# A change to a kernel

A Trainium2 kernel in raw Bass. Each change is traced through the code before it is run; then its result is given, and at the end why.

## The inputs

From the reference program:

~~~python
D_MODEL = 1024
BATCH = 1
SEQ = 1024
DEPTH = 1
MLA_HEADS = 8
MLA_NOPE = 64
MLA_ROPE = 32
MLA_V = 64
MLA_QK = MLA_NOPE + MLA_ROPE
MLA_Q_RANK = 256
MLA_KV_RANK = 128
RET_HEADS = 4
RET_DK = 64
RET_DV = 128
CHUNK = 128
Q_BLOCK = 128
D_FF = 4 * D_MODEL
ROPE_BASE = 10000.0
EPS = 1e-5
MLA_WIDTH = MLA_HEADS * MLA_V
RET_WIDTH = RET_HEADS * RET_DV
MIX_WIDTH = MLA_WIDTH + RET_WIDTH
ALPHA = (2.0 * DEPTH) ** 0.25
BETA = (8.0 * DEPTH) ** -0.25
IN_SPLITS = (MLA_Q_RANK, MLA_KV_RANK, MLA_ROPE,
             RET_HEADS * RET_DK, RET_HEADS * RET_DK, RET_WIDTH, RET_WIDTH)
IN_WIDTH = sum(IN_SPLITS)
IN_OFFSETS = tuple(int(v) for v in np.cumsum(IN_SPLITS)[:-1])
DEPTH_2 = 2
GRID_W = 64
CTX_LEN = 256
EPS_2 = 1e-6
A_WIDTH = D_MODEL // 2
A_CONV_W = 31
B_GROUPS = 4
B_WIDTH = D_MODEL // 2
B_GROUP_DIM = B_WIDTH // B_GROUPS
C_WIDTH = D_MODEL // 2
C_CONV_W = 3
HEAD_DIM = 64
N_Q_HEADS = (D_MODEL // 2) // HEAD_DIM
N_KV_HEADS = max(N_Q_HEADS // 4, 1)
WINDOW = 128
def setup_inputs(seed=0):
    out = dict(first_inputs(seed))
    for name, value in second_inputs(seed + 1).items():
        if name != "x":
            out[name + "_2"] = value
    return out
def setup_inputs(seed=0):
    import zlib
    import numpy as np
    out = dict(_drawn_inputs(seed))
    spreads = {}
    factors = {'ln_in_b': 2.671,
     'b_ada': 5.873,
     'mla_q_norm': 8.0,
     'w_uq': 7.744,
     'mla_kv_norm': 8.0,
     'ret_gn_g': 8.0,
     'ret_gn_b': 8.0,
     'ln1_b': 2.723,
     'ln2_b': 2.805,
     'ctx_2': 44.679,
     'c_ctx_2': 3.06,
     'e_norm_2': 8.0,
     'e_b_mod_2': 5.225,
     'e_a_conv_b_2': 8.0,
     'e_a_ln_g_2': 8.0,
     'e_a_ln_b_2': 8.0,
     'e_a_pw_b_2': 8.0,
     'o_norm_2': 7.707,
     'o_b_mod_2': 3.638,
     'o_sink_2': 8.0,
     'final_norm_2': 24.638}
    for name, (base, spread) in spreads.items():
        noise = np.random.default_rng([zlib.crc32(name.encode()), seed]).standard_normal(out[name].shape)
        drawn = base * np.exp(spread * noise) if base else spread * noise
        out[name] = __import__('jax').numpy.asarray(drawn.astype(out[name].dtype))
    for name, factor in factors.items():
        out[name] = (out[name] * factor).astype(out[name].dtype)
    return out
~~~

## The kernel

This version passes the check below. Parts that the changes do not touch are left out, as marked.

~~~python
from contextlib import ExitStack
import concourse.bass as bass
import numpy as np
from concourse import mybir
F32 = mybir.dt.float32
F32R = mybir.dt.float32r
BF16 = mybir.dt.bfloat16
I32 = mybir.dt.int32
ALU = mybir.AluOpType
ACT = mybir.ActivationFunctionType
AX = mybir.AxisListType
P = 128
D = 1024
KT = D // P
SEQ = 1024
CTX = 256
# ... lines 17 to 109 left out
def build_program(nc, A, out):
    ctx = ExitStack()
    with ctx:
# ... lines 113 to 117 left out
        def S(name):
            mine = named.setdefault(current[0], {})
            if name not in mine:
                mine[name] = banks_of_signals[current[0] % 2][len(mine)]
            return mine[name]
        def whole(name):
            return ctx.enter_context(nc.semaphore(name))
# ... lines 125 to 129 left out
        RAW = [at(f"RAW{s}", [P, KT, P], F32, 32 * kb + 4 * kb * s) for s in range(2)]
        WH = [at(f"WH{s}", [P, KT, P], F32R, 40 * kb + 4 * kb * s) for s in range(2)]
        WL = [at(f"WL{s}", [P, KT, P], F32R, 48 * kb + 4 * kb * s) for s in range(2)]
# ... lines 133 to 143 left out
        MODE = keep("MODE", [P, 24, 2], F32)
# ... lines 145 to 170 left out
        raw_loaded = [whole(f"raw_loaded{s}") for s in range(2)]
        raw_used = [whole(f"raw_used{s}") for s in range(2)]
        w_split = [whole(f"w_split{s}") for s in range(2)]
        unit_done = [whole(f"unit_done{s}") for s in range(2)]
        unit_freed = [whole(f"unit_freed{s}") for s in range(2)]
        left = {k: whole(f"stages_left_by_{k}") for k in ("act", "pe", "dve")}
        w_high = whole("w_high")
        vec_loaded = [whole(f"vec_loaded{s}") for s in range(2)]
        vec_used = [whole(f"vec_used{s}") for s in range(2)]
        vec_count = [0]
        mla_split, mla_values = whole("mla_split"), whole("mla_values")
        x_spilled, x_back = whole("x_spilled"), whole("x_back")
        SPILL = nc.dram_tensor("x_spill", (P, KT, SEQ), F32, kind="Internal").ap()
        split_begun = whole("split_begun")
        q_half = whole("q_half")
        moved = whole("moved")
# ... lines 187 to 190 left out
        def stage(name, progs, raw=None, units=0, dmas=(), per_unit=1):
            n_raw = sum(2 * n for n, _ in raw or [])
            stages.append(dict(name=name, progs=progs, raw=raw or [], r0=count["raw"], u0=count["unit"],
                               units=units, per_unit=per_unit, dmas=list(dmas), dma_end=count["dma"] + 16 * len(dmas)))
            count["raw"] += n_raw
            count["unit"] += units
            count["dma"] += 16 * len(dmas)
        def info(name):
            return next(s for s in stages if s["name"] == name)
        def cols(w, c0):
            return lambda s, i: w[:, bass.ds(c0 + i * 256 + s * P, P)].rearrange("(k p) n -> p k n", p=P)
        def load_unit(sp, r2, s, src, view):
            need(sp, raw_used[s], r2)
            sp.dma_start(view, src).then_inc(raw_loaded[s], 16)
        def split_unit(pool, s, r2, u2):
            pool.wait_ge(raw_loaded[s], r2 * 16 + 16)
            need(pool, unit_done[s], u2)
            pool.sem_inc(split_begun, 1)
            pool.tensor_scalar(WH[s][:], RAW[s][:], 1.0, 0.0, ALU.mult, ALU.add).then_inc(w_high, 1)
            pool.wait_ge(w_high, u2 * 2 + s + 1)
            need(pool, w_split[s], u2)
            pool.tensor_tensor(WL[s][:], RAW[s][:], WH[s][:].bitcast(F32), ALU.subtract).then_inc(w_split[s], 1)
            pool.wait_ge(w_split[s], u2 + 1)
            pool.sem_inc(raw_used[s], 1)
        def split_one(pool, r, U, k):
            raw, hi, lo = RAW[r % 2][:, 0:k, :], WH[U % 2][:, 0:k, :], WL[U % 2][:, 0:k, :]
            pool.wait_ge(raw_loaded[r % 2], (r // 2) * 16 + 16)
            need(pool, unit_done[U % 2], U // 2)
            pool.tensor_scalar(hi, raw, 1.0, 0.0, ALU.mult, ALU.add).then_inc(w_high, 1)
            pool.wait_ge(w_high, U + 1)
            need(pool, w_split[U % 2], U // 2)
            pool.tensor_tensor(lo, raw, hi.bitcast(F32), ALU.subtract).then_inc(w_split[U % 2], 1)
            pool.wait_ge(w_split[U % 2], U // 2 + 1)
            pool.sem_inc(raw_used[r % 2], 1)
        def split_pairs(pool, r0, u0, n_pairs, per_unit):
            turns(pool, n_pairs, lambda i: [split_unit(pool, s, i * per_unit + r0 // 2, i + u0 // 2)
                                            for s in range(2)])
        def gemm_unit(pe, s, u2, T, acts, order=range(KT), ready=None, side=None):
# ... lines 229 to 231 left out
            pe.wait_ge(w_split[s], u2 + 1)
            need(pe, unit_freed[s], u2)
            for j, k in enumerate(order):
                if ready and k in ready:
                    pe.wait_ge(*ready[k])
                for part, i in ((WH, 0), (WH, 1), (WL, 0)):
                    first, last = j == 0 and part is WH and i == 0, j == KT - 1 and part is WL
# ... lines 239 to 241 left out
                    if side:
                        m = pe.matmul(M[s][:, 0:CTX], part[s][:, k, :], side[i][:, k, :], start=first, stop=last)
            m.then_inc(unit_done[s], 1)
        def lead_in(name, T, signal, tiles=range(KT), freed=None, side=None):
            def first_unit(pe):
                ready = {k: (S(signal), i + 1) for i, k in enumerate(tiles)}
                if freed:
                    pe.wait_ge(S(freed[0]), freed[1])
                gemm_unit(pe, 0, info(name)["u0"] // 2, T, (HH, HL),
                          [k for k in range(KT) if k not in ready] + list(tiles), ready, side)
            return first_unit
        def gemm_pairs(pe, u0, n_pairs, T, acts, led=False, side=None):
            def pair(i):
                for s in range(2):
                    if not (led and isinstance(i, int) and s == 0):
                        gemm_unit(pe, s, i + u0 // 2, T, acts, side=side)
# ... lines 258 to 266 left out
        def unit_ready(eng, U):
            eng.wait_ge(unit_done[U % 2], U // 2 + 1)
        MOD_COL = 1000
        class Modulation:
# ... lines 271 to 283 left out
            def rows(self, dve, q):
# ... lines 285 to 299 left out
                dve.sem_inc(vec_used[g % 2], 1)
                if k == KT - 1:
                    dve.sem_inc(S("mod_part"), 1)
# ... lines 303 to 327 left out
        def h_act(act, tag, ready, T, src, scale, shift, high=HH):
            for f in range(KT):
# ... lines 330 to 335 left out
                act.activation(high[:, f, :T], T32[f % 2][:, :T], ACT.Copy).then_inc(S(tag + "_hi"), 1)
        def h_low(dve, tag, f, T, high=HH, low=HL):
            dve.wait_ge(S(tag + "_hi"), f + 1)
            dve.tensor_tensor(low[:, f, :T], T32[f % 2][:, :T], high[:, f, :T].bitcast(F32),
                              ALU.subtract).then_inc(S(tag + "_lo"), 1)
# ... lines 341 to 345 left out
        def start_sp(sp, r0):
# ... lines 347 to 351 left out
        def start_dve(dve):
            dve.memset(ONES[:], 1.0).then_inc(S("ones"), 1)
            dve.wait_ge(moved, info("start")["dma_end"])
# ... lines 355 to 367 left out
            for t in range(NT):
                dve.tensor_scalar(XT[:, t, :], XT[:, t, :], MV[:, t, 0:1], RS[:, t:t + 1], ALU.subtract,
# ... lines 370 to 402 left out
        def start_act(act):
            act.wait_ge(moved, info("start")["dma_end"])
# ... lines 405 to 440 left out
        stage("start", dict(act=start_act, pe=start_pe, dve=start_dve, pool=start_pool, sp_free=start_sp), raw=[(0, None)],
# ... lines 442 to 475 left out
        def win_dve(dve):
            u0 = info("win")["u0"]
            for j in range(16):
                for q in (2 * j, 2 * j + 1):
                    WMOD.rows(dve, q)
                if j < 12:
                    unit_ready(dve, u0 + j)
# ... lines 483 to 492 left out
        def win_act(act):
            u0 = info("win")["u0"]
            act.dma_start(POSI[:], A["positions"].broadcast_to([P, SEQ])).then_inc(S("pos_in"), 16)
            for j in range(12, 16):
                unit_ready(act, u0 + j)
# ... lines 498 to 502 left out
        def win_pe(pe):
            u0 = info("win")["u0"]
            for j in range(16):
                if j:
                    gemm_unit(pe, j % 2, (u0 + j) // 2, SEQ, (HH, HL))
# ... lines 508 to 510 left out
        def win_sp(sp, r0):
            for j in range(4):
                load_unit(sp, (r0 + j) // 2, j % 2, win_unit(j), RAW[j % 2][:])
            gate(sp, current[0])
            for j in range(16):
                if 2 <= j < 10:
                    sp.dma_start(SPILL[:, j - 2, :], X[:, j - 2, :]).then_inc(x_spilled, 16)
                if j >= 4:
                    load_unit(sp, (r0 + j) // 2, j % 2, win_unit(j), RAW[j % 2][:])
# ... lines 520 to 523 left out
        def win_pool(pool):
            r0, u0 = info("win")["r0"], info("win")["u0"]
            for j in range(16):
                split_one(pool, r0 + j, u0 + j, KT)
        stage("win", dict(lead=lead_in("win", SEQ, "li_lo"), act=win_act, pe=win_pe, dve=win_dve, sp_free=win_sp,
# ... lines 529 to 567 left out
        stage("trig", dict(act=trig_act, pe=trig_pe, dve=trig_dve),
# ... lines 569 to 593 left out
        def rpre_pe(pe):
            pe.wait_ge(moved, info("trig")["dma_end"])
# ... lines 596 to 617 left out
        def rpre_act(act):
            for j in range(2):
                act.wait_ge(S("rk_tr"), j + 1)
                for hh in range(2):
                    act.activation(KZ[:, :, j * P + 64 * hh:j * P + 64 * hh + 64],
                                   M[j][:].rearrange("p (t n) -> p t n", n=P)[:, :, 64 * hh:64 * hh + 64],
                                   ACT.Copy, scale=vec("zeta", 2 * j + hh)).then_inc(S("kz"), 1)
        stage("rpre", dict(act=rpre_act, pe=rpre_pe, dve=rpre_dve))
# ... lines 626 to 660 left out
        def ret_dve(dve):
# ... lines 662 to 697 left out
            for h in range(RET_HEADS):
                for c in range(NT):
                    o = VT[:, c, h * P:(h + 1) * P]
                    q = 4 * c + h
                    dve.tensor_scalar(o, o, MV[:, q, 0:1], RS[:, q:q + 1], ALU.subtract, ALU.mult)\
                       .then_inc(S("ret_n"), 1)
            for h in range(RET_HEADS):
# ... lines 705 to 707 left out
                dve.tensor_tensor(HL[:, 4 + h, :], RG[:, h, :], HH[:, 4 + h, :].bitcast(F32),
                                  ALU.subtract).then_inc(S("ret_lo"), 1)
        T32R = [Z(f"T32R{s}", [P, SEQ], F32, 80 + 4 * s) for s in range(2)]
        def ret_act(act):
            for c in range(NT):
                act.wait_ge(S("ret_o"), c + 1)
                act.activation(VT[:, c, :].rearrange("q (p o n) -> q o p n", p=2, o=2),
                               M[c % 2][:].rearrange("q (o p n) -> q o p n", o=2, n=P)[:, :, 0:2, :], ACT.Copy)\
# ... lines 716 to 718 left out
            for h in range(RET_HEADS):
# ... lines 720 to 725 left out
                act.activation(HH[:, 4 + h, :], RG[:, h, :], ACT.Copy).then_inc(S("ret_hi"), 1)
# ... lines 727 to 746 left out
        def ret_pool(pool):
            pool.wait_ge(moved, info("ret")["dma_end"])
# ... lines 749 to 768 left out
            for n, ((hi, lo), src) in enumerate(parts):
                pool.wait_ge(mla_split, n + 2)
                pool.tensor_tensor(lo, src, hi.bitcast(F32), ALU.subtract).then_inc(mla_split, 1)
        N_SPLIT = 2 + 2 * 9
        stage("ret", dict(act=ret_act, pe=ret_turn_pe, dve=ret_dve, pool=ret_pool),
              dmas=[(WUQ[:], A["w_uq"].rearrange("(k p) n -> p k n", p=P)), (WUKV[:], A["w_ukv"])])
        SCALE_M = MLA_QK ** -0.5
        causal, before = MASKS[:, P:2 * P], MASKS[:, 2 * P:3 * P]
# ... lines 777 to 794 left out
        def mla_pe(pe):
# ... lines 796 to 885 left out
            def spread(j):
                take()
                if j == 0:
                    pe.wait_ge(moved, info("mla")["dma_end"])
# ... lines 890 to 954 left out
        def mla_act(act):
            def high(tiles, j, src, done):
                for odd in range(2):
                    act.activation(tiles[(2 * j + odd) % 4][0:NOPE, :], src[64 * odd:64 * odd + 64, :], ACT.Copy)\
# ... lines 959 to 965 left out
            def v_high(j):
# ... lines 967 to 971 left out
                act.activation(VP[:].rearrange("p t (a n) -> p t a n", a=3)[:, :, 0:3:2, :],
                               M[1][:].rearrange("p (t a n) -> p t a n", a=2, n=64), ACT.Copy).then_inc(S("ml_vhi"), 1)
                act.wait_ge(S("ml_vhi"), j + 1)
                act.sem_inc(S("ml_free"), 1)
            def rope_high(r):
                act.wait_ge(S("ml_rot"), 3 * r + 3)
                act.activation(QR[r][0][:], QROT[:], ACT.Copy).then_inc(S("ml_qrh"), 1)
            def put_row(h, c):
                act.wait_ge(S("ml_row"), 2 * h + (1 if c else 2))
                act.activation(QHT[h % 4][96:97, 512 * c:512 * c + 512], M[1][0:1, 0:512], ACT.Copy, scale=-1.0)\
                   .then_inc(S("ml_qrow"), 1)
                act.wait_ge(S("ml_qrow"), 2 * h + (1 if c else 2))
                act.sem_inc(S("ml_free"), 1)
            def chunk(h, c):
# ... lines 986 to 1001 left out
                act.activation(NUM[j][64 * odd:64 * odd + 64, q], G[1][64 * odd:64 * odd + 64, q], ACT.Copy)\
                   .then_inc(S("ml_numer"), 1)
                p = 64 * odd + 32 * c
                act.activation(DEN[j % 2][p:p + 1, :], G[1][64 - 64 * odd:65 - 64 * odd, q], ACT.Copy)\
# ... lines 1006 to 1009 left out
                act.sem_inc(S("ml_num"), 1)
            def out_high(j):
                act.wait_ge(S("ml_norm"), j + 1)
                act.activation(HH[:, j, :], NUM[j][:], ACT.Copy).then_inc(S("ml_outh"), 1)
# ... lines 1014 to 1052 left out
        def mla_dve(dve):
            def low(tiles, highs, j, src, ready, done):
                for odd in range(2):
                    b = (2 * j + odd) % 4
                    dve.wait_ge(ready, 2 * j + odd + 1)
                    dve.tensor_tensor(tiles[b][0:NOPE, :], src[64 * odd:64 * odd + 64, :],
                                      highs[b][0:NOPE, :].bitcast(F32), ALU.subtract).then_inc(done, 1)
                if j:
                    dve.wait_ge(done, 2 * j + 2)
                    dve.sem_inc(S("ml_free"), 1)
# ... lines 1063 to 1066 left out
            def rope_plain(r):
# ... lines 1068 to 1072 left out
                dve.sem_inc(S("ml_free"), 1)
            def rope_swapped(r):
# ... lines 1075 to 1077 left out
                if r:
                    dve.sem_inc(S("ml_free"), 1)
                dve.tensor_tensor(QROT[:], QROT[:], QTMP[:], ALU.add).then_inc(S("ml_rot"), 1)
            def rope_low(r):
                dve.wait_ge(S("ml_qrh"), r + 1)
                dve.tensor_tensor(QR[r][1][:], QROT[:], QR[r][0][:].bitcast(F32), ALU.subtract).then_inc(S("ml_qr"), 1)
# ... lines 1084 to 1094 left out
            def normal(j):
# ... lines 1096 to 1098 left out
                dve.sem_inc(S("ml_free"), 1)
            def out_low(j):
                dve.wait_ge(S("ml_outh"), j + 1)
                dve.tensor_tensor(HL[:, j, :], NUM[j][:], HH[:, j, :].bitcast(F32), ALU.subtract).then_inc(S("ml_out"), 1)
# ... lines 1103 to 1139 left out
        def mla_pool(pool):
            r = slice(NOPE, MLA_QK)
            pool.wait_ge(mla_split, N_SPLIT)
            for b in range(4):
# ... lines 1144 to 1147 left out
                pool.tensor_tensor(KLT[b][r, :], KR[r, :], KHT[b][r, :].bitcast(F32), ALU.subtract).then_inc(S("ml_kr"), 1)
# ... lines 1149 to 1178 left out
        stage("mla", dict(act=mla_act, pe=mla_pe, dve=mla_dve, sp_gated=mla_sp, pool=mla_pool),
              dmas=[(SEL[:], A["sel_mla"])])
        def turn_stage(tag, att, tile0, gate=None, tmp=None):
# ... lines 1182 to 1189 left out
            def dve_(dve):
                for j in range(4):
# ... lines 1192 to 1201 left out
                    dve.tensor_tensor(HL[:, tile0 + j, :], tmp[j % 2][:], HH[:, tile0 + j, :].bitcast(F32),
                                      ALU.subtract).then_inc(S(tag + "_lo"), 1)
            def act_(act):
                for j in range(4):
                    act.wait_ge(S(tag + "_out"), j + 1)
                    act.activation(HH[:, tile0 + j, :], tmp[j % 2][:], ACT.Copy).then_inc(S(tag + "_hi"), 1)
            stage(tag, dict(act=act_, pe=pe_, dve=dve_))
        NSQ = [Z(f"NSQ{s}", [P, SEQ], F32, 4 * s) for s in range(2)]
        NR = Z("NR", [P, SEQ], F32, 8)
        def out_stage(name, w, X_, gate, led, side=None):
# ... lines 1212 to 1220 left out
            def dve_(dve):
                u0 = info(name)["u0"]
                if side:
                    dve.wait_ge(moved, info("ean")["dma_end"])
                for f in range(KT):
                    unit_ready(dve, u0 + f)
                    if side:
                        dve.scalar_tensor_tensor(out=side[0][:, f, :], in0=M[f % 2][:, 0:CTX], scalar=side[1](f),
                                                 in1=side[0][:, f, :], op0=ALU.mult, op1=ALU.add)
# ... lines 1230 to 1234 left out
            def act_(act):
                u0 = info(name)["u0"]
                for f in range(KT):
                    act.wait_ge(unit_freed[(u0 + f) % 2], (u0 + f) // 2 + 1)
# ... lines 1239 to 1241 left out
            def pe_(pe):
                gemm_pairs(pe, info(name)["u0"], 4, SEQ, (HH, HL), led=True, side=side and side[2])
            stage(name, dict(lead=lead_in(name, SEQ, *led, side=side and side[2]), pe=pe_, dve=dve_, act=act_),
# ... lines 1245 to 1257 left out
        def norm_stage(tag, X_, T, mean, eps, finish_dve, finish_act, n_tiles=KT, sq=NSQ, r=NR, gathered=False,
# ... lines 1259 to 1293 left out
            stage(tag, dict(act=act_, pe=pe_, dve=dve_), dmas=dmas)
# ... lines 1295 to 1307 left out
        ct_in = whole("ct_in")
# ... lines 1309 to 1335 left out
        def wf_U(i):
            return info("wf")["u0"] + i
        def wf_sp(sp, r0):
            for i, (kind, c, f, n) in enumerate(WF):
                r = r0 + i
# ... lines 1341 to 1343 left out
                load_unit(sp, r // 2, r % 2, src.rearrange("(k p) n -> p k n", p=P),
                          RAW[r % 2][:, 0:4 if kind == "b" else 8, :])
# ... lines 1346 to 1351 left out
        def wf_pool(pool):
            r0 = info("wf")["r0"]
            pool.wait_ge(mla_values, N_PAIR)
            for i, (kind, c, f, n) in enumerate(WF):
                if i == 1:
                    gate(pool, current[0])
                split_one(pool, r0 + i, wf_U(i), 4 if kind == "b" else 8)
        def wf_unit(pe, i):
            kind, c, f, n = WF[i]
            U, s = wf_U(i), wf_U(i) % 2
            pe.wait_ge(w_split[s], U // 2 + 1)
# ... lines 1363 to 1368 left out
            for j, k in enumerate(order):
# ... lines 1370 to 1376 left out
                for part, moving in ((WH, hi), (WH, lo), (WL, hi)):
                    for h in ((0, 1) if n == 2 else (n,)):
                        m = pe.matmul(G[s][:, half(h)], part[s][:, k, :], moving[:, half(h)],
                                      start=(j == 0 and part is WH and moving is hi),
                                      stop=(j == len(order) - 1 and part is WL))
            m.then_inc(unit_done[s], 1)
# ... lines 1383 to 1406 left out
        def wf_act(act):
# ... lines 1408 to 1420 left out
            def first_finish(h):
                act.wait_ge(S("l1_gs"), 3)
                for f in range(KT):
# ... lines 1424 to 1430 left out
                    act.activation(HH[:, f, half(h)], HT[f % 2][:], ACT.Copy).then_inc(S("l1_hi"), 1)
# ... lines 1432 to 1445 left out
            def feed(u):
# ... lines 1447 to 1456 left out
                act.activation(FHT[(4 * c + j) % N_F][:, cc], t[:, cc], ACT.Copy).then_inc(S("ff_hi"), 1)
# ... lines 1458 to 1482 left out
        def wf_dve(dve):
            def freed(u):
                U = wf_U(WF_AT[u])
# ... lines 1486 to 1504 left out
            def feed_low(u):
# ... lines 1506 to 1508 left out
                dve.tensor_tensor(FLT[k][:, cc], T2[a % 2][:, cc], FHT[k][:, cc].bitcast(F32), ALU.subtract)\
# ... lines 1510 to 1537 left out
            def low(f, h):
                dve.wait_ge(S("l1_hi"), KT * h + f + 1)
                dve.tensor_tensor(HL[:, f, half(h)], HT[f % 2][:], HH[:, f, half(h)].bitcast(F32), ALU.subtract)\
# ... lines 1541 to 1625 left out
        stage("wf", dict(lead=wf_lead, act=wf_act, pe=wf_pe, dve=wf_dve, sp_free=wf_sp, pool=wf_pool),
              raw=[(len(WF) // 2, None)], units=len(WF))
        def rms_h(tag, X_, T, layer, c, gathered=True, r_known=None, high=HH, low=HL, sq=NSQ, r=NR, dmas=(),
# ... lines 1629 to 1643 left out
                norm_stage(tag, X_, T, False, "eps2", dve_, act_, gathered=gathered, sq=sq, r=r, dmas=dmas,
                           begin_dve=begin_dve)
            else:
                stage(tag, dict(act=lambda act: act_(act, tag), dve=lambda dve: dve_(dve, tag, r_known)), dmas=dmas)
        XC = Z("XC", [P, KT, CTX], F32, 28)
        HHC, HLC = Z("HHC", [P, KT, CTX], F32R, 36), Z("HLC", [P, KT, CTX], F32R, 44)
        CSPILL = nc.dram_tensor("c_spill", (P, KT, CTX), F32, kind="Internal").ap()
        def cin_pe(pe):
            ones_sum(pe, G[0], SEQ, [ER]).then_inc(S("er_sum"), 1)
            pe.wait_ge(ct_in, 32)
            for q in range(4):
                if q >= 2:
                    pe.wait_ge(S("cin_x"), q - 1)
                for f in range(2 * q, 2 * q + 2):
                    for t in range(2):
                        m = pe.transpose(M[q % 2][:, 256 * (f % 2) + t * P:256 * (f % 2) + (t + 1) * P],
                                         CT[:, t, f * P:(f + 1) * P], IDENT[:])
                m.then_inc(S("cin_tr"), 1)
        def cin_dve(dve):
            for q in range(4):
                dve.wait_ge(S("cin_tr"), q + 1)
                dve.tensor_copy(XC[:, 2 * q:2 * q + 2, :].rearrange("p a b -> p (a b)"), M[q % 2][:, 0:512])\
                   .then_inc(S("cin_x"), 1)
        def cin_act(act):
            act.wait_ge(S("er_sum"), 1)
            act.activation(ER[:], G[0][:], ACT.Sqrt, bias=vec("eps2"), scale=1.0 / D).then_inc(S("er_sd"), 1)
        stage("cin", dict(act=cin_act, pe=cin_pe, dve=cin_dve), dmas=[(SPILL[:, f, :], X[:, f, :]) for f in range(KT)])
        def invert_er(dve):
            dve.reciprocal(ER[:], ER[:]).then_inc(S("er"), 1)
        rms_h("cn", XC, CTX, 0, 1, gathered=False, high=HHC, low=HLC, begin_dve=invert_er)
        rms_h("en", X, SEQ, 0, 0, r_known=ER, dmas=[(CSPILL, XC[:])])
        VB, GB = at("VB", [P, 4, SEQ], F32, 0), at("GB", [P, 4, SEQ], F32, 16 * kb)
        VBC, GBC, GAC = [Z(n, [P, 4, CTX], F32, 4 * i) for i, n in enumerate(("VBC", "GBC", "GAC"))]
        GA = Z("GA", [P, 4, SEQ], F32, 12)
        ACC, ACCC = Z("ACC", [P, SEQ], F32, 28), Z("ACCC", [P, CTX], F32, 32)
        UC = Z("UC", [P, 4, CTX + 2 * PAD], F32, 52)
        U = Z("U", [P, 4, SEQ + 2 * PAD], F32, 57)
        SG, SGC = Z("SG", [P, SEQ], F32, 73.5), Z("SGC", [P, CTX], F32, 77.5)
        ein_cols = [x for j in range(4) for x in (512 + P * j, P * j)] + \
            [1536 + P * j for j in range(4)] + [2048 + P * j for j in range(4)] + [1024 + P * j for j in range(4)]
        def conv(dve, a, b):
            for q in range(a, b):
                j, k = divmod(q, CONV_W)
                wk = V[:, VEC["conv_w"] + j * CONV_W + k:VEC["conv_w"] + j * CONV_W + k + 1]
                if k == 0:
                    dve.wait_ge(S("ein_u"), 1 + j + 1)
                    if j:
                        dve.wait_ge(S("ein_cv"), 2 * j)
                for i, (u, acc, T) in enumerate(((U, ACC, SEQ), (UC, ACCC, CTX))):
                    tap = S(("ein_tap", "ein_ctap")[i])
                    if q:
                        dve.wait_ge(tap, q)
                    if k == 0:
                        dve.tensor_scalar(acc[:], u[:, j, k:k + T], wk, vec("conv_b", j), ALU.mult, ALU.add)\
                           .then_inc(tap, 1)
                    else:
                        dve.scalar_tensor_tensor(out=acc[:], in0=u[:, j, k:k + T], scalar=wk, in1=acc[:], op0=ALU.mult,
                                                 op1=ALU.add).then_inc(tap, 1)
                if k == CONV_W - 1:
                    for i, (u, acc, T) in enumerate(((U, ACC, SEQ), (UC, ACCC, CTX))):
                        dve.wait_ge(S(("ein_tap", "ein_ctap")[i]), q + 1)
                        dve.tensor_copy(u[:, j, 0:T], acc[:]).then_inc(S("ein_cv"), 1)
        def ein_dve(dve):
            u0 = info("ein")["u0"]
            dve.wait_ge(moved, info("en")["dma_end"])
            for u, T in ((U, SEQ), (UC, CTX)):
                dve.memset(u[:, :, 0:PAD], 0.0).then_inc(S("ein_pad"), 1)
                dve.memset(u[:, :, PAD + T:2 * PAD + T], 0.0).then_inc(S("ein_pad"), 1)
            dve.wait_ge(S("ein_pad"), 4)
            dve.sem_inc(S("ein_u"), 1)
            step = 0
            for j in range(4):
                unit_ready(dve, u0 + 2 * j + 1)
                dve.wait_ge(unit_freed[0], u0 // 2 + j + 1)
                dve.tensor_tensor(U[:, j, PAD:PAD + SEQ], G[1][:], SG[:], ALU.mult).then_inc(S("ein_m"), 1)
                dve.tensor_tensor(UC[:, j, PAD:PAD + CTX], M[1][:, 0:CTX], SGC[:], ALU.mult).then_inc(S("ein_m"), 1)
                dve.wait_ge(S("ein_m"), 2 * j + 2)
                dve.sem_inc(S("ein_u"), 1)
                dve.sem_inc(unit_freed[1], 1)
                if j < 3:
# ... lines 1724 to 1729 stand in the diff
            for j in range(4):
                unit_ready(act, u0 + 2 * j)
                if j:
                    act.wait_ge(S("ein_u"), j + 1)
                act.activation(SG[:], G[0][:], ACT.Sigmoid).then_inc(S("ein_a"), 1)
                act.activation(SGC[:], M[0][:, 0:CTX], ACT.Sigmoid).then_inc(S("ein_a"), 1)
# ... lines 1736 to 1741 stand in the diff
                unit_ready(act, U_)
                f = ACT.Copy if j < 4 else ACT.Silu
                act.activation((VB, GB, GA)[j // 4][:, j % 4, :], G[U_ % 2][:], f).then_inc(S("ein_a"), 1)
                act.activation((VBC, GBC, GAC)[j // 4][:, j % 4, :], M[U_ % 2][:, 0:CTX], f).then_inc(S("ein_a"), 1)
# ... lines 1746 to 1754 stand in the diff
        VPC, VQC = Z("VPC", [P, 2, 512], F32, 36), Z("VQC", [P, 2, 512], F32, 44)
        FW = Z("FW", [P, 4, P], F32, 96)
        DFTD = Z("DFTD", [P, 256], F32, 98)
        PQ = Z("PQ", [P, 4, 2, P], F32, 99)
        EV = [Z(f"EV{s}", [P, 512], F32, 28 + 2 * s) for s in range(2)]
        YB = Z("YB", [P, SEQ], F32, 32)
        YBC, EVC = Z("YBC", [P, 4, CTX], F32, 84), Z("EVC", [P, 512], F32, 88)
        AR, ARC = Z("AR", [P, SEQ], F32, 73.5), Z("ARC", [P, CTX], F32, 77.5)
        ASQ = [Z(f"ASQ{s}", [P, SEQ], F32, 128 + 4 * s) for s in range(2)]
        ASQC = [Z(f"ASQC{s}", [P, CTX], F32, 136 + s) for s in range(2)]
        sums_of = ((U, AR, ASQ, SEQ), (UC, ARC, ASQC, CTX))
        N_DFT = NT + 2
        banks = [[ps[j // 2][:, 512 * (j % 2):512 * (j % 2) + 512] for j in range(4)] for ps in (G, M)]
        banks_c = [banks[0][0], banks[0][2]]
        def dft_tile(t):
            if t < NT:
                return (VB, VP_, VQ_, t) + divmod(t, NT // 2) + (512,)
            return VBC, VPC, VQC, t - NT, t - NT, 0, P
        def efo_pe(pe):
            pe.wait_ge(moved, info("efo")["dma_end"])
            for q in range(2):
                for g in range(4):
                    m = pe.matmul(M[q][:, g * P:(g + 1) * P], DFTD[:, q * P:(q + 1) * P], FW[:, g, :], start=True,
                                  stop=True)
            m.then_inc(S("ef_pq"), 1)
            pe.wait_ge(S("ef_pqs"), 2)
            pe.wait_ge(S("ef_sum"), 6)
            ones_sum(pe, M[0], SEQ, [AR])
            ones_sum(pe, M[1], CTX, [ARC]).then_inc(S("ef_mean"), 1)
            for t in range(N_DFT):
                src, _, _, _, par, i, _ = dft_tile(t)
                if t >= 2:
                    pe.wait_ge(S("ef_v"), 2 * (t - 1))
                first = 2 * P * i + par
                for g in range(4):
                    m = pe.matmul(G[t % 2][:, g * 256:(g + 1) * 256], src[:, g, first:first + 2 * P - 1:2],
                                  PQ[:, g, :, :].rearrange("p a b -> p (a b)"), start=True, stop=True)
                m.then_inc(S("ef_vp"), 1)
            pe.wait_ge(S("ef_v"), 2 * N_DFT)
            r0 = info("efo")["r0"]
            for t in range(N_DFT):
                _, vp, vq, tt, par, i, half = dft_tile(t)
                pe.wait_ge(raw_loaded[t % 2], 16 * ((r0 + t) // 2 + 1))
                if t == NT // 2:
                    pe.wait_ge(S("ef_cen"), 8)
                if t == NT:
                    pe.wait_ge(S("ef_ev"), 3)
                tab = RAW[t % 2][:].rearrange("p k n -> p (k n)")
                for g in range(4):
                    dst = banks[par][g] if t < NT else banks_c[par][:, g * P:(g + 1) * P]
                    for q, vv in enumerate((vp, vq)):
                        m = pe.matmul(dst, vv[:, tt, g * P:(g + 1) * P], tab[:, q * half:(q + 1) * half],
                                      start=(i == 0 and q == 0), stop=(q == 1 and (t >= NT or i == NT // 2 - 1)))
                m.then_inc(raw_used[t % 2], 1)
        def efo_act(act):
            act.wait_ge(S("ef_pq"), 1)
            for q in range(2):
                act.activation(PQ[:, :, q, :], M[q][:, 0:512].rearrange("p (g n) -> p g n", n=P), ACT.Copy,
                               scale=float(SEQ) ** -0.5).then_inc(S("ef_pqs"), 1)
            for i, (u, _, sq, T) in enumerate(sums_of):
                for j in range(4):
                    act.wait_ge(S("ef_cen"), 4 * i + j + 1)
                    if j >= 2:
                        act.wait_ge(S("ef_acc"), 3 * i + max(j - 2, 1))
                    act.activation(sq[j % 2][:], u[:, j, 0:T], ACT.Square).then_inc(S("ef_sq"), 1)
            r0 = info("efo")["r0"]
            for s in range(2):
                act.wait_ge(raw_used[s], (r0 + NT) // 2)
            for g in range(4):
                if g >= 2:
                    act.wait_ge(S("ef_y"), 2 * (g - 1))
                act.activation(EV[g % 2][:], banks[0][g], ACT.Copy).then_inc(S("ef_ev"), 1)
                act.wait_ge(S("ef_gate"), g + 1)
                act.activation(HH[:, 4 + g, :], YB[:], ACT.Copy).then_inc(S("ef_hi"), 1)
            for s in range(2):
                act.wait_ge(raw_used[s], (r0 + N_DFT) // 2)
            act.activation(EVC[:], banks_c[0], ACT.Copy).then_inc(S("ef_ev"), 1)
            act.wait_ge(S("ef_gate"), 5)
            act.activation(HHC[:, 4:8, :], YBC[:], ACT.Copy).then_inc(S("ef_hi"), 1)
        def efo_dve(dve):
# ... lines 1835 to 1864 left out
            r0 = info("efo")["r0"]
            for s in range(2):
                dve.wait_ge(raw_used[s], (r0 + NT) // 2)
            for g in range(4):
# ... lines 1869 to 1877 left out
                dve.tensor_tensor(HL[:, 4 + g, :], YB[:], HH[:, 4 + g, :].bitcast(F32), ALU.subtract)\
# ... lines 1879 to 1887 left out
            dve.tensor_tensor(HLC[:, 4:8, :], YBC[:], HHC[:, 4:8, :].bitcast(F32), ALU.subtract).then_inc(S("ef_lo"), 1)
        def efo_sp(sp, r0):
            for t in range(N_DFT):
                src = A[f"dft_{SEQ}"][t * P:(t + 1) * P, :] if t < NT else A[f"dft_{CTX}"][(t - NT) * P:(t - NT + 1) * P, :]
                load_unit(sp, (r0 + t) // 2, t % 2, src,
                          RAW[t % 2][:].rearrange("p k n -> p (k n)")[:, 0:SEQ if t < NT else CTX])
        stage("efo", dict(act=efo_act, pe=efo_pe, dve=efo_dve, sp_free=efo_sp), raw=[(N_DFT // 2, None)],
# ... lines 1895 to 1917 left out
        stage("ean", dict(act=ean_act, pe=ean_pe, dve=ean_dve),
              dmas=[(XC[:], CSPILL)] + [(X[:, f, :], SPILL[:, f, :]) for f in range(KT)])
        def epw_pe(pe):
            r0 = info("epw")["r0"]
            for j in range(4):
                pe.wait_ge(raw_loaded[j % 2], 16 * ((r0 + j) // 2 + 1))
                if j >= 2:
                    pe.wait_ge(S("ep_g"), 2 * (j - 1))
                for k in range(4):
                    for n in range(2):
                        pe.matmul(G[j % 2][:, n * 512:(n + 1) * 512], RAW[j % 2][:, k, :],
                                  U[:, k, n * 512:(n + 1) * 512], start=(k == 0), stop=(k == 3))
                    m = pe.matmul(M[j % 2][:, 0:CTX], RAW[j % 2][:, k, :], UC[:, k, 0:CTX], start=(k == 0), stop=(k == 3))
                m.then_inc(raw_used[j % 2], 1)
        def epw_dve(dve):
            r0 = info("epw")["r0"]
            for j in range(4):
                dve.wait_ge(raw_used[j % 2], (r0 + j) // 2 + 1)
# ... lines 1936 to 1939 left out
                dve.tensor_tensor(HL[:, j, :], GA[:, j, :], HH[:, j, :].bitcast(F32), ALU.subtract)\
                   .then_inc(S("ep_part"), 1)
                dve.tensor_tensor(HLC[:, j, :], GAC[:, j, :], HHC[:, j, :].bitcast(F32), ALU.subtract)\
                   .then_inc(S("ep_part"), 1)
                dve.wait_ge(S("ep_part"), 2 * j + 2)
                dve.sem_inc(S("ep_lo"), 1)
        def epw_act(act):
            for j in range(4):
                for i, (hi, g) in enumerate(((HH, GA), (HHC, GAC))):
                    act.wait_ge(S("ep_g"), 2 * j + i + 1)
                    act.activation(hi[:, j, :], g[:, j, :], ACT.Copy).then_inc(S("ep_hi"), 1)
        def epw_sp(sp, r0):
            for j in range(4):
                load_unit(sp, (r0 + j) // 2, j % 2, A["e_a_pw_w"][:, j * P:(j + 1) * P].rearrange("(k p) n -> p k n", p=P),
                          RAW[j % 2][:, 0:4, :])
        stage("epw", dict(act=epw_act, pe=epw_pe, dve=epw_dve, sp_free=epw_sp), raw=[(2, None)])
        out_stage("eout", A["e_w_out"], X, lambda f: MODE[:, 16 + f, 0:1], ("ep_lo", range(4), ("ep_g", 6)),
                  side=(XC, lambda f: MODE[:, 16 + f, 1:2], (HHC, HLC)))
# ... lines 1958 to 1961 left out
        def ckv_act(act):
            u0 = info("ckv")["u0"]
            for j, dst in enumerate((KC, CV)):
                unit_ready(act, u0 + j)
                act.activation(dst[:], G[j][:, 0:CTX], ACT.Copy).then_inc(unit_freed[j], 1)
            act.wait_ge(S("ckv_tr"), 1)
            act.activation(VC[:].rearrange("p a b -> p (a b)"), M[0][:, 0:CTX], ACT.Copy).then_inc(S("ckv_v"), 1)
        def ckv_pe(pe):
            u0 = info("ckv")["u0"]
            gemm_pairs(pe, u0, 1, CTX, (HH, HL), led=True)
            pe.wait_ge(unit_freed[1], u0 // 2 + 1)
# ... lines 1973 to 1975 left out
        stage("ckv", dict(lead=lead_in("ckv", CTX, "ckn_lo"), act=ckv_act, pe=ckv_pe),
# ... lines 1977 to 1989 left out
        def odd_act(act):
            u0 = info("odd")["u0"]
            for j in range(26):
                kind = odd_units[j][0]
                if j < 16 and j % 2:
                    continue
                unit_ready(act, u0 + j)
                if j < 16:
                    if j:
                        act.wait_ge(S("odd_p"), j // 2)
                    act.activation(TG[:], G[0][:], ACT.Copy if kind == "s" else ACT.Silu).then_inc(unit_freed[0], 1)
                elif j < 22:
                    dst = OQ[:, j - 16, :] if j < 20 else (OK, OV)[j - 20][:]
                    act.activation(dst, G[j % 2][:], ACT.Copy).then_inc(unit_freed[j % 2], 1)
# ... lines 2004 to 2020 left out
        def odd_dve(dve):
            u0 = info("odd")["u0"]
            dve.memset(SX[:, :, 0:1], 0.0).then_inc(S("odd_z"), 1)
            dve.memset(SX[:, :, SEQ + 1:SEQ + 2], 0.0).then_inc(S("odd_z"), 1)
            for j in range(8):
                unit_ready(dve, u0 + 2 * j + 1)
                dve.wait_ge(unit_freed[0], u0 // 2 + j + 1)
# ... lines 2028 to 2030 left out
                dve.sem_inc(unit_freed[1], 1)
                if j >= 4:
                    three_taps(dve, j - 4)
        def odd_sp(sp, r0):
            for j in range(26):
                view = RAW[j % 2][:]
                kind, c0 = odd_units[j]
                if kind == "q":
                    sp.wait_ge(raw_used[j % 2], (r0 + j) // 2)
# ... lines 2040 to 2043 left out
                    sp.dma_start(view[:, :, HEAD:P], A["o_w_in"][:, c0:c0 + HEAD].rearrange("(k p) n -> p k n", p=P))\
                      .then_inc(raw_loaded[j % 2], 16)
                else:
                    load_unit(sp, (r0 + j) // 2, j % 2, A["o_w_in"][:, c0:c0 + P].rearrange("(k p) n -> p k n", p=P),
                              view)
        stage("odd", dict(lead=lead_in("odd", SEQ, "on_lo"), act=odd_act, dve=odd_dve,
                          pe=lambda pe: gemm_pairs(pe, info("odd")["u0"], 13, SEQ, (HH, HL), led=True),
# ... lines 2051 to 2060 left out
        def opre_pe(pe):
# ... lines 2062 to 2064 left out
            pe.wait_ge(moved, info("opre")["dma_end"])
# ... lines 2066 to 2078 left out
        def opre_dve(dve):
            for j in range(4):
                dve.wait_ge(S("oc_hi"), j + 1)
                dve.tensor_tensor(HL[:, j, :], CB[:, j, :], HH[:, j, :].bitcast(F32), ALU.subtract)\
                   .then_inc(S("oc_lo"), 1)
            dve.wait_ge(S("oc_lo"), 4)
            def low(j):
                src, hi, lo = split_parts(j)
                dve.wait_ge(S("oj_hi"), j + 1)
                dve.tensor_tensor(lo, src, hi[:].bitcast(F32), ALU.subtract).then_inc(S("oj_lo"), 1)
# ... lines 2089 to 2094 left out
        def opre_act(act):
            act.wait_ge(S("ov_tr"), 1)
            act.activation(WVT[:].rearrange("p t n -> p (t n)"), M[1][:], ACT.Copy).then_inc(S("ov_out"), 1)
            for j in range(4):
                act.activation(HH[:, j, :], CB[:, j, :], ACT.Copy).then_inc(S("oc_hi"), 1)
            act.wait_ge(S("oc_lo"), 4)
            for j in range(6):
                src, hi, _ = split_parts(j)
                act.wait_ge(S("or_rot"), 2 if j < 2 else 2 * j)
                act.activation(hi[:], src, ACT.Copy).then_inc(S("oj_hi"), 1)
# ... lines 2105 to 2131 left out
        stage("opre", dict(act=opre_act, pe=opre_pe, dve=opre_dve, sp_gated=opre_sp),
# ... lines 2133 to 2195 left out
        def wa_dve(dve):
            dve.tensor_scalar(NSINK[:], vec("sink", 0, N_Q), -1.0, None, ALU.mult).then_inc(S("wa_nsink"), 1)
            dve.wait_ge(S("wa_nsink"), 1)
            def smax(i):
# ... lines 2200 to 2206 left out
                if h == N_Q - 1:
                    dve.wait_ge(S("wa_neg"), i + 1)
                    dve.tensor_tensor(WSINK[:, n % 2, :], WNEG[:, n % 2, :], NSINK[:], ALU.subtract)\
# ... lines 2210 to 2253 left out
        stage("wa", dict(act=wa_act, pe=wa_pe, dve=wa_dve), dmas=[(GF[:], A["final_gain"].broadcast_to([P, D]))])
# ... lines 2255 to 2268 left out
        def st_dve(dve):
# ... lines 2270 to 2272 left out
            dve.wait_ge(moved, info("wa")["dma_end"])
# ... lines 2274 to 2288 left out
        stage("store", dict(act=st_act, pe=st_pe, dve=st_dve))
# ... lines 2290 to 2293 left out
        def walk(eng, key):
            for n, st in enumerate(stages):
# ... lines 2296 to 2303 left out
                if key == "pe" and n + 1 < len(stages) and "lead" in stages[n + 1]["progs"]:
                    stages[n + 1]["progs"]["lead"](eng)
                eng.drain().then_inc(left[key], 1)
        @block.sync
        def _(sp):
            for n, st in enumerate(stages):
# ... lines 2310 to 2313 left out
                if "sp_free" in st["progs"]:
                    st["progs"]["sp_free"](sp, st["r0"])
                    continue
                r = st["r0"]
                for n_pairs, src in st["raw"]:
                    if n_pairs == 1:
                        for s in range(2):
                            load_unit(sp, r // 2, s, src(s, 0), RAW[s][:])
                    else:
                        def pair(i, r=r, src=src):
                            for s in range(2):
                                load_unit(sp, i + r // 2, s, src(s, i), RAW[s][:])
# ... lines 2326 to 2328 left out
        def _(pool):
            for n, st in enumerate(stages):
# ... lines 2331 to 2338 left out
                elif st["units"]:
                    split_pairs(pool, st["r0"], st["u0"], st["units"] // 2, st["per_unit"])
# ... lines 2341 to 2394 left out
~~~

## The check

Each version is built for the chip and then run in the instruction-level simulator with its race detector on. The run must end, and the outputs must be finite and agree with the reference within bounds. A version can fail by a data race, a semaphore race, a deadlock, NaN or inf, wrong values, a read of memory that it has not written, or a refusal by the build. The simulator fills memory that was never written with NaN and refuses most reads of bytes that still belong to an earlier tile.

## Change 1, to the kernel above

~~~diff
--- before.py
+++ after.py
@@ -1724,6 +1724,26 @@
                     conv(dve, step, step + 12)
                     step += 12
             conv(dve, step, 4 * CONV_W)
+        def ein_high(act, i):
+            r, U_ = info("ein")["r0"] + i, info("ein")["u0"] + i
+            if 2 <= i < 20:
+                act.wait_ge(raw_loaded[r % 2], (r // 2) * 16 + 16)
+                act.wait_ge(unit_done[U_ % 2], U_ // 2)
+                act.activation(WH[U_ % 2][:], RAW[r % 2][:], ACT.Copy).then_inc(S("ein_wh"), 1)
+        def ein_pool(pool):
+            r0, u0 = info("ein")["r0"], info("ein")["u0"]
+            for i in range(20):
+                r, U_ = r0 + i, u0 + i
+                if i < 2:
+                    split_one(pool, r, U_, KT)
+                    continue
+                pool.wait_ge(S("ein_wh"), i - 1)
+                pool.sem_inc(w_high, 1)
+                pool.wait_ge(w_split[U_ % 2], U_ // 2)
+                pool.tensor_tensor(WL[U_ % 2][:], RAW[r % 2][:], WH[U_ % 2][:].bitcast(F32), ALU.subtract)\
+                    .then_inc(w_split[U_ % 2], 1)
+                pool.wait_ge(w_split[U_ % 2], U_ // 2 + 1)
+                pool.sem_inc(raw_used[r % 2], 1)
         def ein_act(act):
             u0 = info("ein")["u0"]
             n = 0
@@ -1736,6 +1756,8 @@
                 n += 2
                 act.wait_ge(S("ein_a"), n)
                 act.sem_inc(unit_freed[0], 1)
+                ein_high(act, 2 * j + 2)
+                ein_high(act, 2 * j + 3)
             act.wait_ge(moved, info("en")["dma_end"])
             for j in range(12):
                 U_ = u0 + 8 + j
@@ -1746,9 +1768,10 @@
                 n += 2
                 act.wait_ge(S("ein_a"), n)
                 act.sem_inc(unit_freed[U_ % 2], 1)
+                ein_high(act, 10 + j)
         def ein_src(j):
             return A["e_w_in"][:, ein_cols[j]:ein_cols[j] + P].rearrange("(k p) n -> p k n", p=P)
-        stage("ein", dict(lead=lead_in("ein", SEQ, "en_lo", side=(HHC, HLC)), act=ein_act, dve=ein_dve,
+        stage("ein", dict(lead=lead_in("ein", SEQ, "en_lo", side=(HHC, HLC)), act=ein_act, dve=ein_dve, pool=ein_pool,
                           pe=lambda pe: gemm_pairs(pe, info("ein")["u0"], 10, SEQ, (HH, HL), led=True, side=(HHC, HLC))),
               raw=[(1, lambda s, i, j=j: ein_src(2 * j + s)) for j in range(10)], units=20)
         VP_, VQ_ = Z("EVP", [P, NT, 512], F32, 80), Z("EVQ", [P, NT, 512], F32, 112)
~~~

### Trace

1. The diff, hunk by hunk.
 - Hunk 1 adds `ein_high(act, i)`. For i = 2..19 it waits on `raw_loaded` and `unit_done`, writes `WH[U_ % 2]` from `RAW[r % 2]` on ScalarE, and increments `S("ein_wh")`.
 - Hunk 1 also adds `ein_pool`. It runs `split_one` for i = 0, 1. After that it waits on `S("ein_wh")`, increments `w_high`, writes `WL`, and increments `w_split` and `raw_used`.
 - Hunk 2 puts `ein_high(2j+2)` and `ein_high(2j+3)` in the first ScalarE loop.
 - Hunk 3 puts `ein_high(10+j)` in the second loop, and registers `pool=ein_pool`.

2. Coverage of the indices. The first loop, j = 0..3, gives i = 2..9. The second, j = 0..9, gives 10..19. At j = 10, 11 the index is 20, 21 and `2 <= i < 20` skips it. That makes 18 increments of `ein_wh`. The pool waits for `i - 1`: 1 at i = 2, 9 at i = 10, 18 at i = 19. Counts match.

3. Operands. `activation(WH[...], RAW[...], ACT.Copy)` has SBUF on both sides, [128, 8, 128], F32 to F32R. ScalarE already writes F32R tiles from fp32 in `HH[:, j, :]` copies. The remaining `tensor_tensor` is the one from `split_one`. No new memory is taken, and GpSimd touches no PSUM.

4. Can ScalarE block itself? At j = 0, after `act.sem_inc(unit_freed[0], 1)`, `ein_high(act, 2)` needs `unit_done` from unit 0, already seen. `ein_high(act, 3)` needs unit 1 done. Its weights come from `split_one` at i = 1, which needs nothing from `ein_wh`. At j = 1, unit 2 needs `ein_wh` = 1, given. `ein_high(act, 5)` needs unit 3 done, which needs VectorE to free slot 1 after unit 1; VectorE waits there for `unit_freed[0]`, which ScalarE has already raised. The printed `conv` waits are on `ein_u`, `ein_cv` and its own taps. In the second loop i = 10 + j needs unit 8 + j done, just waited for. No cycle appears.

5. Are WH, WL and RAW ordered, taking `ein_wh` as a true count? The new WH write follows `unit_done` of unit U-2. That matmul group itself waited on `w_split`, hence on the pool's last read of the old WH. The pool drops its own `raw_loaded` and `unit_done` waits, but both hold through ScalarE's waits before the activation whose completion raises `ein_wh`. `raw_used` rises only after the WL instruction completes, after ScalarE's read of RAW. All of this depends on `ein_wh` meaning what its name says.

6. `w_high`: `split_one` waits for U + 1 in later stages, so one increment per unit must persist. `pool.sem_inc(w_high, 1)` supplies it for 18 units, and two come from `split_one`. Every increment is made by the same queue. The total is unchanged at 20, so this count closes.

7. Where does `S("ein_wh")` live? `mine[name] = banks_of_signals[current[0] % 2][len(mine)]`. It is not a semaphore of its own. It is a slot in a bank shared by every stage of the same parity, numbered in the order of naming within the stage. The stage order is `cin`, `cn`, `en`, `ein`, so `cn` is two stages before `ein` and uses the same bank. The cross-stage signals of pool and sync (`raw_loaded`, `w_split`, `w_high`, `mla_split`) are made with `whole` instead.

8. Does something hold the pool until the bank belongs to `ein`? `ein_pool` has no `gate`. The pool's walk, lines 2331 to 2338, is partly left out, so a gate before the program has to be tested by consequence. `ein` has a `lead`: in stage `en`, PE calls `lead_in` before `eng.drain().then_inc(left[key], 1)`. That runs `gemm_unit` for unit u0, which waits for `w_split[0]`, raised by `split_one` at i = 0. A gate on PE having left `en` before `ein_pool` would therefore lock up. The passing `win` stage has the same form, a `lead` plus `pool=win_pool` with no gate inside, and `wf_pool` calls `gate(pool, current[0])` itself only at `i == 1`, after the lead's unit. So the pool enters these programs ungated, and the gate must come from the body.

9. How early does the pool reach its first `ein_wh` wait? `cin`, `cn` and `en` show no pool program and no units. After `wf`'s last split the pool's next split is in `ein`. `split_one` at i = 0 and 1 waits for `raw_loaded`, `unit_done[U % 2]` at U // 2 (the last `wf` units) and its own `w_high` and `w_split`. The loads of r0 and r0+1 wait only for `raw_used`; their sync-side branch head is left out, but the lead needs r0 before `en` is left. None of the printed waits requires `cn` to be finished, or `ein` to be entered. So `pool.wait_ge(S("ein_wh"), 1)` can stand pending before `ein` is entered, while the same physical semaphore may still hold an earlier stage's count.

10. Follow the value. The slot number depends on the naming order. `cn` is a norm stage with several signals raised per tile, and `ein_wh` is named early if the pool or ScalarE body is traced early. With a `cn` signal in that slot, the wait for 1 is met by an increment of `cn` rather than by `ein_high(act, 2)`. The bank must also be brought back to zero between stages of one parity. That reset is ordered by `left` of act, pe and dve; `left` has no pool entry. A clear therefore stands unordered with the pool's wait. If the stale value is accepted, the pool subtracts a WH that ScalarE has not written and may overtake RAW loading, so a data race follows behind it.

11. Could the other end close it? The last wait, for 18, is met before PE can finish units 18 and 19, so the pool leaves the signal before the stage ends. The late side is sound; only the early side is open. ScalarE's increments are inside its own gated stage and are fine.

12. Weighing. Data ordering, counts and progress hold if `ein_wh` is private. It is a recycled bank signal waited on by an engine that runs ahead of the stage without `gate`. The first fault expected is at that wait: increments of an earlier stage, or the bank's clear, are unordered with it. The data race on WH and WL is a consequence. The hidden slot numbers and clearing lines leave some doubt.

Verdict before the run: it fails with a semaphore race (chance of passing: 12 in 100).

### Result

The version failed with a semaphore race.

~~~text
SemaphoreRace: Pool (I-2410) waits for semaphore $100 stage_signal_0_0 >= 1 but is not ordered after DVE (I-6753) (cleared it to 0), which can make it false again: on hardware the wait may pass before that, after it, or never.
~~~

## Trying a fix

Steps 7 to 10 and 12 found this fault: Pool's I-2410 is the ungated wait for S("ein_wh") >= 1 on recycled $100 stage_signal_0_0; I-6753 is DVE's clear of that slot. A gate before i = 2 supplies the order. split_begun, dropped with split_unit, is restored too.

~~~diff
--- before.py
+++ after.py
@@ -1736,7 +1736,10 @@
                 r, U_ = r0 + i, u0 + i
                 if i < 2:
-                    split_one(pool, r, U_, KT)
+                    split_unit(pool, r % 2, r // 2, U_ // 2)
                     continue
+                if i == 2:
+                    gate(pool, current[0])
                 pool.wait_ge(S("ein_wh"), i - 1)
+                pool.sem_inc(split_begun, 1)
                 pool.sem_inc(w_high, 1)
                 pool.wait_ge(w_split[U_ % 2], U_ // 2)
~~~

The gate likely waits until act, pe and dve have left en, hence after DVE's clear. Units 0 and 1 stay ahead of it, so the lead in en still gets its weights and no cycle forms. split_unit and the added increment keep split_begun at 20 for the stage and w_high at one per unit. The remaining risk is where the hidden clear stands relative to left, or a second fault that the first hid; both seem smaller than the evidence from wf_pool's gate. Chance of passing: 82 in 100.

The patched version passed the check.

The run confirms that, with all the lines of the patch in, Pool's waits pass the check; the patched version was not run on a chip. This cures the fault. Little is given up: units 0 and 1 stay before the gate, and unit 2 needs ScalarE's copy inside `ein` anyway. What `gate` waits for was a guess at left-out lines. The `split_begun` increments were not tested alone, and no waiter on them is printed.

## Why change 1 failed

A wait on a recycled signal that a leftover count can meet must be ordered after the clear that prepares it; a correct number of increments does not supply that order. `left` covers `act`, `pe` and `dve`; an engine that runs ahead needs that order from a gate or from another signal raised after the clear. Before the change, `split_pairs` used signals made with `whole`, and Pool needed no gate for them.

A chip would be exposed too: with a leftover count of 1 or more, Pool may pass, raise `w_high`, and read `WH` and `RAW` before ScalarE has written `WH`. The Trainium skill's overview says engines run in parallel and synchronize only through semaphores. Wrong weights are likely; not run.

The trace in hindsight. The verdict was right. Steps 7 and 8 decided it and hold. The message settles the doubt in step 12 about the unseen clear. Step 10's "With a `cn` signal in that slot" stays a guess: the message does not say which stage's count could stand there. Steps 8 and 9 rested partly on left-out walk lines. Step 6 counted `w_high` but the trace passed over `split_begun`, which `split_unit` raised and the change dropped. Step 6 also gives the waits of later stages to `split_one`, but its printed callers outside `ein` are `win_pool` and `wf_pool`, which come earlier; `split_unit` waits for the same count, so the sum stands. In step 11 the wait for 18 holds back unit 19 alone; unit 18 needs only the wait for 17, and the conclusion stands. The data race named as a consequence was not shown by a run, and none was reported for the patched version.

To carry over. When a handshake is added to an engine that runs ahead of the stage, check whether its semaphore comes from a per-stage bank that is cleared and reused, and whether that engine is ordered after the clear before its first wait.
